# A change to a kernel

A Trainium2 kernel in raw Bass. Each change is traced through the code before it is run; then its result is given, and at the end why.

## The inputs

From the reference program:

~~~python
D_MODEL = 1024
BATCH = 1
SEQ = 1024
DEPTH = 1
DEC_BATCH = 8
DEC_SEQ = 1
PAST_LEN = 4096
PAGE_SIZE = 128
D_MIX = D_MODEL
NSA_WIDTH = D_MIX // 2
SSM_WIDTH = D_MIX - NSA_WIDTH
HEAD_DIM = 64
N_HEADS = NSA_WIDTH // HEAD_DIM
N_KV = 2
GQA = N_HEADS // N_KV
KV_WIDTH = N_KV * HEAD_DIM
N_BRANCH = 3
CMP_BLOCK = 32
SEL_BLOCK = 64
CMP_PER_SEL = SEL_BLOCK // CMP_BLOCK
N_SEL = 16
WINDOW = 512
WIN_QBLOCK = 128
SEL_QCHUNK = 32
SSM_GROUP = 16
N_SSM_GROUPS = SSM_WIDTH // SSM_GROUP
SSM_STATE = 64
N_BUCKETS = 32
MAX_DISTANCE = 128
N_MEM = 256
MEM_HEADS = 4
MEM_HEAD_DIM = 128
MEM_WIDTH = MEM_HEADS * MEM_HEAD_DIM
D_FF = -(-(8 * D_MODEL) // (3 * 256)) * 256
EPS = 1e-6
NEG = -1e30
TINY = 1e-30
FORCE = 1e4
SCALE = HEAD_DIM ** -0.5
MEM_SCALE = MEM_HEAD_DIM ** -0.5
OFF_KVC = NSA_WIDTH
OFF_KVS = OFF_KVC + 2 * KV_WIDTH
OFF_KVW = OFF_KVS + 2 * KV_WIDTH
OFF_GATE = OFF_KVW + 2 * KV_WIDTH
OFF_U = OFF_GATE + N_HEADS * N_BRANCH
IN_COLS = OFF_U + SSM_WIDTH
~~~

The reference program's inputs, by name, type and shape:

~~~text
x_prompt: float32 [1, 1024, 1024]
x_sample: float32 [8, 1, 1024]
cache_kv_cmp: float32 [1, 320, 128, 2, 2, 64]
cache_kv_sel: float32 [1, 320, 128, 2, 2, 64]
cache_kv_win: float32 [1, 8, 512, 2, 2, 64]
state_ssm_re: float32 [1, 8, 32, 64]
state_ssm_im: float32 [1, 8, 32, 64]
cache_mem_kv: float32 [1, 8, 256, 2, 4, 128]
page_table: int32 [8, 32]
mem_prompt: float32 [1, 256, 1024]
w_in: float32 [1, 1024, 1816]
w_out: float32 [1, 1024, 1024]
norm_g: float32 [1, 6, 1024]
grp_norm_g: float32 [1, 1024]
cmp_pos: float32 [1, 2, 32, 64]
cmp_proj: float32 [1, 2, 64, 64]
rel_bias: float32 [32, 8]
ssm_a_re: float32 [1, 32, 64]
ssm_a_im: float32 [1, 32, 64]
ssm_b_re: float32 [1, 32, 64, 16]
ssm_b_im: float32 [1, 32, 64, 16]
ssm_c_re: float32 [1, 32, 16, 64]
ssm_c_im: float32 [1, 32, 16, 64]
ssm_d: float32 [1, 512]
ssm_log_dt: float32 [1, 32]
glu_w: float32 [1, 512, 512]
glu_b: float32 [1, 512]
mem_norm_g: float32 [1, 1024]
xq: float32 [1, 1024, 512]
xkv: float32 [1, 1024, 1024]
xo: float32 [1, 512, 1024]
ffn_wi: float32 [1, 1024, 5632]
ffn_wo: float32 [1, 2816, 1024]
~~~

## The kernel

This version passes the check below. Parts that the changes do not touch are left out, as marked.

~~~python
from contextlib import ExitStack
from math import log, pi
import numpy as np
import concourse.bass as bass
from concourse import mybir
F32 = mybir.dt.float32
F32R = mybir.dt.float32r
I32 = mybir.dt.int32
U32 = mybir.dt.uint32
ALU = mybir.AluOpType
ACT = mybir.ActivationFunctionType
X = mybir.AxisListType.X
P = 128
D = 1024
KD = D // P
T = 1024
NT = T // P
DB = 8
TC = T + DB
# ... lines 20 to 49 left out
XH = 4
NM = 256
EPS = 1e-6
TINY = 1e-30
SC = HD ** -0.5
NEG = -1e30 / SC
FLOOR = -1e20 / SC
XSC = P ** -0.5
# ... lines 58 to 91 left out
TAIL = [("glu", 0), ("gT", 0), ("gT", 1), ("gT", 2)] + [("n0", i) for i in range(4)]
TAIL += [("glu", 1), ("gT", 3)] + [("n0", i) for i in range(4, NT)]
TAIL += [("wT", b) for b in range(DB)] + [("gT", 4), "wS", ("gT", 5), ("glu", 2), "wP", ("gT", 6), "wO", ("gT", 7), ("glu", 3)]
TAIL += [("gT", n) for n in range(8, 2 * DB)]
KV_AT = {4: 1, 8: 2, 13: 3, 18: 5, 22: 6, 26: 7}
# ... lines 97 to 102 stand in the diff
        if i <= NT:
            order.append((f"b{n}", i))
        if i == 1:
            order.append(("rs", n))
        if i >= LAG:
            order.append((f"f{n}", i - LAG))
    return order
def psum_plan():
    order = ["par"] + [("n1", i) for i in range(NT + 1)] + ["C", "h0"]
    order += [("in", m, c) for m in range(4, 6) for c in range(2)]
    order += [("mn", i) for i in range(2)]
    order += [("in", m, c) for m in range(6, 8) for c in range(2)]
    order += [("mk", c) for c in range(8)]
    order += [("SA", 0)]
    for j in range(NPAIR):
        order += ([("SA", j + 1)] if j + 1 < NPAIR else []) + [("SB", j)]
# ... lines 119 to 124 left out
    order += ["ys", "st"] + [("sst", q) for q in range(4)]
    n = len(attention_units())
    for a in range(n + AHEAD + 1):
        if a < n:
            order.append(("SC", a))
        if AHEAD <= a < n + AHEAD:
            order.append(("TR", a - AHEAD))
        if a > AHEAD:
            order.append(("PV", a - AHEAD - 1))
        order += BETWEEN.get(a, [])
    for key in TAIL:
        order += [key + (0,), key + (1,)] if key[0] == "glu" else [key]
    order += ["gS"] + [("ss", c) for c in range(2)] + ["gP", "gO", "oT0", "oT1"]
    order += [("n0", NT)]
    order += [("wo", m, c) for m in range(8) for c in range(2)]
# ... lines 140 to 150 stand in the diff
        if item[0] == "o":
            order += [("wf", item[1], item[2] + n, c) for n in range(2) for c in range(2)]
        else:
            order += [item + (c,) for c in range(2)]
    order += [("b3", i) for i in range(NT + 1)]
    return {k: n for n, k in enumerate(order)}
def hymba_step(nc, x_prompt, x_sample, cache_kv_cmp, cache_kv_sel, cache_kv_win, state_ssm_re, state_ssm_im,
               cache_mem_kv, page_table, mem_prompt, w_in, w_out, norm_g, grp_norm_g, cmp_pos, cmp_proj,
               rel_bias, ssm_a_re, ssm_a_im, ssm_b_re, ssm_b_im, ssm_c_re, ssm_c_im, ssm_d, ssm_log_dt,
               glu_w, glu_b, mem_norm_g, xq, xkv, xo, ffn_wi, ffn_wo,
               y_prompt, y_sample, p_kv_cmp, p_kv_sel, p_kv_win, p_ssm_re, p_ssm_im, p_mem_kv,
               s_kv_cmp, s_kv_sel, s_kv_win, s_ssm_re, s_ssm_im):
    U = psum_plan()
    AT = attention_units()
    ctx = ExitStack()
    with ctx:
        def sb(name, shape, dt=F32):
            return ctx.enter_context(nc.sbuf_tensor(name, shape, dt))
        def sem(name):
            return ctx.enter_context(nc.semaphore(name))
# ... lines 171 to 182 left out
        st = sb("st", [P, 64])
# ... lines 184 to 202 left out
        A = sb("A", [P, 49504])
        def at(first, *shape):
            n = int(np.prod(shape))
            v = A[:, first:first + n]
            if len(shape) == 2:
                v = v.rearrange("p (a b) -> p a b", b=shape[1])
            elif len(shape) == 3:
                v = v.rearrange("p (a b c) -> p a b c", b=shape[1], c=shape[2])
            elif len(shape) == 4:
                v = v.rearrange("p (a b c d) -> p a b c d", b=shape[1], c=shape[2], d=shape[3])
            return v
# ... lines 214 to 231 left out
        NS = 4
# ... lines 233 to 273 left out
        BT = at(18464, NH, T)
# ... lines 275 to 309 left out
        yT = at(37152, KD, TC)
        q2T = at(26720, XH, TC)
        mkv = at(30848, 2, D)
        mkT = at(46432, XH, NM)
        grow = at(45408, D)
        tb = at(45408, 4, D)
        ysum = [None, at(18496, TC), at(45408, TC)]
# ... lines 317 to 330 stand in the diff
        hL = exact("hL", 9216, KD, TC)
        hRaw = exact("hRaw", 9216, KD, TC, dt=F32)
        gH = exact("gH", 26720, FG, TC)
        gL = exact("gL", 26720 + FG * TC, FG, TC)
        gRaw = exact("gRaw", 26720 + FG * TC, FG, TC, dt=F32)
        wRaw = exact("wRaw", 33056, NS, KD * P, dt=F32)
        mAH = exact("mAH", 44896, 4, TC)
        mSH = exact("mSH", 22624, 4, TC)
        mH = [mAH[:, k] for k in range(4)] + [mSH[:, k] for k in range(4)]
        mRaw = [None] + [exact(f"mS{k}", 10208 + k * TC, TC, dt=F32) for k in range(4)]
        mAL = exact("mAL", 14336, 4, TC)
        mL = [mAL[:, k] for k in range(4)] + [exact(f"mSL{k}", 10208 + k * TC, TC) for k in range(4)]
# ... lines 343 to 347 left out
        def slot(key):
            s = U[key] % 4
            return PS[:, 2 * s:2 * s + 2, :].rearrange("p a b -> p (a b)")
        def chunked(key):
            s = U[key] % 4
# ... lines 353 to 358 stand in the diff
        w_loaded = [sem(f"w_loaded{s}") for s in range(NS)]
        consts = sem("consts")
        params = sem("params")
        x_in = [sem(f"x_in{s}") for s in range(NT + 1)]
# ... lines 363 to 373 left out
        y_sum = sem("y_sum")
        mem_stat = sem("mem_stat")
        on_stat = sem("on_stat")
        oF_ready = sem("oF_ready")
# ... lines 378 to 384 stand in the diff
        rt_ready = sem("rt_ready")
        kv_stored = [sem(f"kv_stored{s}") for s in range(2)]
        kv_ready = sem("kv_ready")
        prod_ready = sem("prod_ready")
# ... lines 389 to 426 left out
        grow_in = sem("grow_in")
        res_stat = sem("res_stat")
        res_sum = sem("res_sum")
        res_norm = sem("res_norm")
# ... lines 431 to 438 stand in the diff
        m_lo = sem("m_lo")
        ms_hi = sem("ms_hi")
        ms_lo = sem("ms_lo")
        mt_hi = sem("mt_hi")
# ... lines 443 to 455 left out
        def full(eng, key):
            eng.wait_ge(filled, U[key] + 1)
        def read_out(eng, key):
            eng.wait_ge(emptied[U[key] % 4], U[key] // 4 + 1)
        def free(ins, key):
            ins.then_inc(emptied[U[key] % 4], 1)
        class Own:
            def __init__(self, eng, s):
                self.eng, self.sem, self.n = eng, s, 0
            def step(self, ins):
                ins.then_inc(self.sem, 1)
                self.n += 1
            def settle(self):
                self.eng.wait_ge(self.sem, self.n)
            def then(self, ins):
                self.step(ins)
                self.settle()
        stream = []
        wi_, wo_ = w_in[0], w_out[0]
        def weights_in(m):
            c0 = m * P if m < 4 else OFF_U + (m - 4) * P
            stream.append((wi_[:, c0:c0 + P], KD, ("in", m, 1)))
        for m in range(4, 8):
            weights_in(m)
        for m in range(8):
            stream.append((xkv[0][:, m * P:(m + 1) * P], KD, ("mk", m)))
        first_q = len(stream)
        for m in range(4):
            weights_in(m)
        first_glu = len(stream)
        for m in range(2):
            stream.append((glu_w[0][:, m * P:(m + 1) * P], 4, ("glu", m, 1)))
        for m in range(2, 4):
            stream.append((glu_w[0][:, m * P:(m + 1) * P], 4, ("glu", m, 1)))
        first_wo = len(stream)
        for m in range(8):
# ... lines 492 to 497 stand in the diff
        first_ffn = len(stream)
        for item in ffn:
            if item[0] == "o":
                tiles = group_tiles(item[1])
                src = ffn_wo[0][tiles[0] * P:(tiles[-1] + 1) * P, item[2] * P:(item[2] + 2) * P]
                stream.append((src, len(tiles), None))
            else:
                c0 = item[1] * P + (DFF if item[0] == "u" else 0)
                stream.append((ffn_wi[0][:, c0:c0 + P], KD, None))
# ... lines 507 to 517 left out
        def _(sp):
            for i in range(NT + 1):
                c0, n = token_tile(i)
                src = x_prompt[0, c0:c0 + n, :] if i < NT else x_sample[:, 0, :]
                sp.dma_start(xin[0:n, i, :], src).then_inc(x_in[i], 16)
            def state_parameters():
                with nc.allow_non_contiguous_dma(reason="rows of 16 numbers"):
                    for part, src in enumerate((ssm_b_re, ssm_b_im)):
                        sp.dma_start(braw[:, part], src[0].rearrange("(j a) p i -> (a p) j i", a=2)).then_inc(b_in, 16)
# ... lines 527 to 529 left out
                for part, src in enumerate((state_ssm_re, state_ssm_im)):
                    sp.dma_start(h0row[0:DB, part], src[0].rearrange("b g p -> b (g p)")).then_inc(c_in, 16)
            def past_parameters():
                with nc.allow_non_contiguous_dma(reason="page numbers, one for each compressed block"):
                    for b in range(DB):
                        sp.dma_start(ptc[:, b:b + 1], bass.AP(page_table.tensor, b * NPAGE, [[1, NPAGE], [0, 4], [1, 1]])).then_inc(pt_in, 16)
                sp.dma_start(ptrow[:, :], bass.AP(page_table.tensor, 0, [[NPAGE, DB], [0, NH], [1, NPAGE]])).then_inc(pt_in, 16)
                for n in range(4):
                    for c in range(2):
                        sp.dma_start(posP[32 * n:32 * n + 32, c * P:(c + 1) * P].rearrange("l (g d) -> l g d", g=2),
                                     bass.AP(cmp_pos.tensor, c * CB * HD, [[HD, CB], [0, NKV], [1, HD]])).then_inc(pos_in, 16)
                sp.wait_ge(pblk_zero, 1)
                for c in range(2):
                    for h in range(2):
                        sp.dma_start(pblk[64 * h:64 * h + 64, c, 64 * h:64 * h + 64], cmp_proj[0, c]).then_inc(pos_in, 16)
            for it, (src, kt, _) in enumerate(stream):
                if it == 2:
                    state_parameters()
                    full(sp, ("n1", 1))
                    sp.dma_start(mrow, mem_prompt[0].rearrange("(i p) d -> p i d", p=P)).then_inc(mem_in, 16)
                if it == NS:
                    past_parameters()
                if it == first_q:
# ... lines 553 to 558 stand in the diff
                    sp.wait_ge(rows_saved, 64)
                    for b in range(DB):
                        sp.dma_start(bass.AP(s_kv_win.tensor, b * WIN * 256, [[256, WIN - 1], [1, 256]]),
                                     bass.AP(cache_kv_win.tensor, (b * WIN + 1) * 256, [[256, WIN - 1], [1, 256]])).then_inc(win_stored, 16)
                    sp.dma_start(bass.AP(s_kv_win.tensor, (WIN - 1) * 256, [[WIN * 256, DB], [1, 256]]), win_row).then_inc(win_stored, 16)
                    full(sp, ("SC", len(AT) - 1))
                elif it >= NS and not first_glu < it < first_glu + NS:
                    full(sp, stream[it - NS][2])
                if it == first_glu + 2:
                    sp.wait_ge(win_stored, 16 * (DB + 1))
                    for b in range(DB):
                        rows = s_kv_win[0, b].rearrange("(p r) c g d -> p r c (g d)", r=4)
                        sp.dma_start(wK[:, b], rows[:, :, 0]).then_inc(nbuf_in, 16)
                        sp.dma_start(wV[:, b], rows[:, :, 1]).then_inc(nbuf_in, 16)
                cols_ = src.shape[1]
                ring_slot = wRaw[:, it % NS] if it in split_number else wring[:, it % NS].rearrange("p k n -> p (k n)")
                sp.dma_start(ring_slot[:, 0:kt * cols_]
                             .rearrange("p (k n) -> p k n", n=cols_),
                             src.rearrange("(k p) n -> p k n", p=P)).then_inc(w_loaded[it % NS], 16)
        @block.tensor
        def _(pe):
            item = [0]
            def open_(key):
                if U[key] >= 4:
                    pe.wait_ge(emptied[U[key] % 4], U[key] // 4)
                return slot(key)
            def mm(out, lhsT, rhs, start=True, stop=True):
                return nc.tensor.matmul(out, lhsT=lhsT, rhs=rhs, start=start, stop=stop, skip_group_check=True)
            def tr(out, in_):
                b, n = in_.base_partition(), in_.shape[0]
                return nc.tensor.transpose(out, in_, ident[b:b + n, b:b + n])
# ... lines 590 to 592 left out
            def next_weights():
                it = item[0]
                item[0] += 1
                pe.wait_ge(w_loaded[it % NS], 16 * (it // NS + 1))
# ... lines 597 to 624 left out
            tr(s[:, 128:128 + NPAIR], drow[0:NPAIR]).then_inc(filled, 1)
# ... lines 626 to 684 left out
            for j in range(NPAIR):
# ... lines 686 to 693 left out
                mm(s[:, 528:528 + NC], Tm[j % 2], U2[:, j]).then_inc(filled, 1)
# ... lines 695 to 707 left out
            mm(s[0:32, 32:32 + P], csum[:, 1], pblk[:, 1]).then_inc(filled, 1)
# ... lines 709 to 732 left out
            tr(s[0:32, 0:P], H[:, NC].rearrange("p a j -> p (a j)")).then_inc(filled, 1)
# ... lines 734 to 739 left out
            def compressed_branch(key):
# ... lines 741 to 749 left out
                elif key[0] == "sP":
# ... lines 751 to 754 left out
                    mm(s[:, P:2 * P], summ[:, b, P:2 * P], pblk[:, 1]).then_inc(filled, 1)
# ... lines 756 to 763 left out
                elif key == "sps":
                    pe.wait_ge(pc_ready, 1)
                    s = open_(key)
                    mm(s[0:64, 0:P], same[:, :], Pc[0:64]).then_inc(filled, 1)
                elif key == "scT":
                    s = open_(key)
                    tr(s[:, 0:64], Pc[0:64]).then_inc(filled, 1)
# ... lines 771 to 776 left out
                elif key == "ix1":
                    pe.wait_ge(phys_ready, 1)
                    s = open_(key)
                    tr(s[0:SLOTS, 0:64], phys[0:64, 0:SLOTS]).then_inc(filled, 1)
                elif key == "ix2":
                    read_out(pe, "ix1")
                    s = open_(key)
                    mm(s[0:SL, 0:64], spread[:, :], p15[0:SLOTS]).then_inc(filled, 1)
# ... lines 785 to 955 left out
            def residual(n):
# ... lines 957 to 959 left out
                for i in range(NT + 1 + LAG):
# ... lines 961 to 969 left out
                    if i >= LAG:
# ... lines 971 to 974 left out
                        for k in range(KD):
                            ins = tr(s[:, k * P:k * P + r], tb[0:r, t % 4, k * P:(k + 1) * P])
# ... lines 977 to 986 left out
            for h in range(XH):
                for i in range(2):
                    ins = tr(s[:, (2 * h + i) * P:(2 * h + i + 1) * P], mkv[:, i, h * P:(h + 1) * P])
            ins.then_inc(filled, 1)
# ... lines 991 to 1025 stand in the diff
                    s = open_(("XS", i))
                    for h in range(XH):
                        ins = mm(s[:, h * NM:(h + 1) * NM], q2T[:, h, i * P:(i + 1) * P], mkT[:, h])
# ... lines 1029 to 1035 stand in the diff
                    ins.then_inc(filled, 1)
                if i >= 3:
                    t = i - 3
                    read_out(pe, ("XT", t))
                    s = open_(("XO", t))
                    for h in range(XH):
                        for c in range(2):
# ... lines 1043 to 1049 stand in the diff
            residual(2)
            pe.wait_ge(h_lo, NT + 1)
            for it, tile in enumerate(ffn):
                pe.wait_ge(w_lo, NWO + it + 1)
                wh, wl = wH[it % 2], wL[it % 2]
# ... lines 1055 to 1083 left out
        def _(pool):
# ... lines 1085 to 1117 left out
            g.tensor_copy(dtrow[0:NPAIR].rearrange("j (a p) -> j a p", a=2),
                          dt2[:, :].unsqueeze(2).to_broadcast([NPAIR, 2, 64])).then_inc(consts, 1)
# ... lines 1120 to 1194 left out
            def gather(n):
                b, gg = n // 2, n % 2
                col = b * 8 + 4 * gg
                pool.indirect_dma_start(out=gring[n % 3][0:SL], out_offset=None, in_=pool_s,
                                        in_offset=bass.IndirectOffsetOnAxis(ap=line[:, col:col + 1], axis=0))\
# ... lines 1200 to 1207 left out
                pool.wait_ge(vs_ready, n - 2)
                gather(n)
            full(pool, ("gT", 2 * DB - 1))
            pool.wait_ge(vs_ready, 2 * DB)
# ... lines 1212 to 1227 stand in the diff
                dst = y_prompt[0, i * P:(i + 1) * P] if i < NT else y_sample[:, 0]
                pool.dma_start(dst, x1[0:n, i]).then_inc(stored, 16)
            pool.wait_ge(stored, 16 * (NT + 1))
            pool.wait_ge(mkv_out, 16)
# ... lines 1232 to 1237 left out
        def _(act):
            own = Own(act, act_own)
            a_ = nc.scalar
            def f(out, in_, func=ACT.Copy, **kw):
                return a_.activation(out, in_, func, **kw)
# ... lines 1243 to 1251 left out
            act.dma_start(drow[0:NPAIR].rearrange("j (l c) -> j l c", l=L4),
                          bass.AP(ssm_d.tensor, 0, [[32, NPAIR], [0, L4], [1, 32]])).then_inc(params, 16)
            act.wait_ge(consts, 4)
            def mean_square(i):
# ... lines 1256 to 1258 left out
                f(st[0:n, 16 + i:17 + i], st[0:n, i:i + 1], ACT.Sqrt, scale=1.0 / D, bias=eps_c[0:n]).then_inc(rt_ready, 1)
# ... lines 1260 to 1262 left out
            f(prm[:, 0], cols[:, 104:120], ACT.Exp).then_inc(s5_fun, 1)
            act.wait_ge(s5_arg, 2)
            f(prm[:, 2], prm[:, 1], ACT.Exp).then_inc(s5_fun, 1)
# ... lines 1266 to 1268 left out
            for i in range(2):
                own.then(f(junk2, mrow[:, i], ACT.Square, accum_out=st[:, i:i + 1]))
                f(st[:, 16 + i:17 + i], st[:, i:i + 1], ACT.Sqrt, scale=1.0 / D, bias=eps_c[:, :]).then_inc(mem_stat, 1)
# ... lines 1272 to 1311 left out
            for i in range(NT + 1):
# ... lines 1313 to 1319 left out
                f(kvst[0:n, i % 2, 0:KVC], slot(("kv", i))[0:n, 0:KVC]).then_inc(kv_ready, 1)
# ... lines 1321 to 1346 left out
            act.sem_inc(states_staged, 1)
# ... lines 1348 to 1353 left out
            act.sem_inc(states_staged, 1)
            def softmax_rows(n, src_ready, stat, x, s, scale=SC):
                act.wait_ge(src_ready, n)
                f(x, x, ACT.Exp, bias=st[0:s, 33:34], scale=scale, accum_out=st[0:s, 34:35]).then_inc(stat, 1)
# ... lines 1358 to 1374 left out
            def weights_hi(n):
                item, it = split[n]
                act.wait_ge(w_loaded[it % NS], 16 * (it // NS + 1))
# ... lines 1378 to 1380 left out
                f(parts_at(n)[0][:, 0:size], wRaw[:, it % NS, 0:size]).then_inc(w_hi, 1)
# ... lines 1382 to 1393 left out
            for a in range(n_at + AHEAD + 1):
# ... lines 1395 to 1398 left out
                if a < n_at and br == 0:
                    act.wait_ge(c_raw, i + 1)
                    f(Pm[:, a % NPM, 0:NH * nk], Pm[:, a % NPM, 0:NH * nk], ACT.Exp, scale=SC).then_inc(exp_ready, 1)
                elif a < n_at:
                    r = a % 8 + (40 if br == 2 and i >= 4 else 0)
                    read_out(act, ("SC", a))
                    f(Pm[:, a % NPM, 0:nk], Pm[:, a % NPM, 0:nk], ACT.Exp, bias=st[:, r:r + 1], scale=-1.0,
                      accum_out=st[:, 16 + a % 8:17 + a % 8]).then_inc(exp_ready, 1)
# ... lines 1407 to 1416 left out
            def glu_out(m):
                for c in range(2):
                    key = ("glu", m, c)
                    full(act, key)
                    if c == 0:
                        ins = f(oF[:, m, 0:2 * CH].rearrange("p (a n) -> p a n", a=2), chunked(key), ACT.Sigmoid,
                                bias=cols[:, 64 + m:65 + m])
# ... lines 1424 to 1426 left out
            def output_square(i):
# ... lines 1428 to 1430 left out
                f(st[0:n, c + 1:c + 2], st[0:n, c:c + 1], ACT.Sqrt, scale=1.0 / 512, bias=eps_c[0:n]).then_inc(on_stat, 1)
# ... lines 1432 to 1459 left out
            for c in range(2):
                key = ("ss", c)
                full(act, key)
                if c == 0:
                    ins = f(RS[:, 0:2 * CH].rearrange("p (a n) -> p a n", a=2), chunked(key), ACT.Sqrt,
                            scale=1.0 / 512, bias=eps_c[:, :])
# ... lines 1466 to 1471 left out
            for k in range(4):
                f(mH[k][:, 0:T].rearrange("p (i t) -> p i t", t=P), oNT[:, :, k]).then_inc(m_hi, 1)
# ... lines 1474 to 1486 left out
            f(mAH[:, :, T:TC], oST).then_inc(mt_hi, 1)
# ... lines 1488 to 1491 left out
            def gained_out(stage, n, m):
# ... lines 1493 to 1508 left out
                act.sem_inc(y_sq, 1)
            def residual(n):
# ... lines 1511 to 1522 left out
                free(f(st[0:DB, 16 + NT:17 + NT], slot(("rs", n))[0:DB, NT:NT + 1], ACT.Sqrt, scale=1.0 / D,
                       bias=eps_c[0:DB]), ("rs", n))
                def scaled(i):
# ... lines 1526 to 1529 left out
                    f(tb[0:r, i % 4], x1[0:r, i], scale=st[0:r, 25 + i % 4:26 + i % 4]).then_inc(res_norm, 1)
                for i in range(NT + 1):
# ... lines 1532 to 1534 left out
                    f(st[0:r, 48 + i:49 + i], st[0:r, 32 + i:33 + i], ACT.Sqrt, scale=1.0 / D,
                      bias=eps_c[0:r]).then_inc(res_stat2, 1)
# ... lines 1537 to 1544 left out
            def last_residual():
                full(act, ("wf", NGRP - 1, 7, 1))
                act.dma_start(grow, bass.AP(norm_g.tensor, 5 * D, [[0, P], [1, D]])).then_inc(grow_in, 16)
                for i in range(NT + 1):
                    r = token_tile(i)[1]
                    full(act, ("b3", i))
                    own.then(f(junkR[0:r], slot(("b3", i))[0:r], ACT.Square, accum_out=st[0:r, i:i + 1]))
                    f(st[0:r, 16 + i:17 + i], st[0:r, i:i + 1], ACT.Sqrt, scale=1.0 / D, bias=eps_c[0:r]).then_inc(res_stat, 1)
            residual(1)
            full(act, "mT")
# ... lines 1555 to 1571 stand in the diff
                    for h in range(XH):
# ... lines 1573 to 1584 stand in the diff
            for it, item in enumerate(ffn):
                if it + 1 < FFN_ITEMS:
                    weights_hi(NWO + it + 1)
                n = item[1] % FG
                if item[0] == "g":
# ... lines 1590 to 1593 left out
                    free(f(gRaw[:, n, 2 * CH:TC], chunked(item + (1,))[:, 0], ACT.Silu), item + (1,))
                elif item[0] == "u":
# ... lines 1596 to 1599 left out
        def _(dve):
# ... lines 1601 to 1626 left out
            def normalise(i):
# ... lines 1628 to 1630 left out
                v.tensor_scalar(xin[0:n, i], xin[0:n, i], st[0:n, 32 + i:33 + i], None, ALU.mult).then_inc(xn_ready, 1)
# ... lines 1632 to 1657 left out
            dve.sem_inc(s5_arg, 1)
# ... lines 1659 to 1702 left out
            for i in range(2):
                dve.wait_ge(mem_stat, i + 1)
                own.then(v.reciprocal(st[:, 32 + i:33 + i], st[:, 16 + i:17 + i]))
                v.tensor_scalar(mrow[:, i], mrow[:, i], st[:, 32 + i:33 + i], None, ALU.mult).then_inc(mem_norm, 1)
# ... lines 1707 to 1723 left out
            def states_in(m):
# ... lines 1725 to 1732 left out
                v.tensor_copy(uS[:, m], uTm[:, m % 2, T:TC]).then_inc(uT_ready, 1)
# ... lines 1734 to 1747 left out
            dve.sem_inc(s5_built, 1)
# ... lines 1749 to 1751 left out
            dve.sem_inc(u_moved, 1)
# ... lines 1753 to 1823 left out
            dve.sem_inc(s5_states, 1)
            dve.sem_inc(hs_ready, 1)
# ... lines 1826 to 1851 left out
            dve.sem_inc(y_ready, 1)
            def softmax_in(out, x, bias, release=None):
# ... lines 1854 to 1858 left out
                v.tensor_scalar(st[0:64, 33:34], st[0:64, 32:33], -SC, None, ALU.mult).then_inc(pw_raw, 1)
# ... lines 1860 to 1864 left out
            def weigh_line(n):
# ... lines 1866 to 1869 left out
                tt(r, r, posB.rearrange("p r (c d) -> p (r c) d", c=2).unsqueeze(2)
                   .to_broadcast([P, 2 * ROWS, NKV, HD])).then_inc(weighted, 1)
            def add_line(n):
# ... lines 1873 to 1880 left out
                if k == 3:
                    read_out(dve, key)
                    dve.sem_inc(summ_ready, 1)
            def compressed_branch(key):
# ... lines 1885 to 1891 left out
                elif key == "sps":
# ... lines 1893 to 1915 left out
                    v.tensor_reduce(phys[0:64, 0:SLOTS], onehot[0:64], X, ALU.add).then_inc(phys_ready, 1)
                elif key == "ix2":
# ... lines 1918 to 1920 left out
                    dve.sem_inc(line_ready, 1)
# ... lines 1922 to 1932 left out
            for a in range(n_at + AHEAD + 1):
# ... lines 1934 to 1948 left out
                if a < n_at:
# ... lines 1950 to 1971 left out
                    else:
                        bias = BT[:, h, x0 + k0:x0 + k0 + nk]
                        if br == 2 and i >= 4:
                            own.then(v.tensor_tensor_reduce(out=Pm[:, a % NPM, 0:P], in0=s[:, 0:P], in1=far[:, h],
                                                            scale=-SC, scalar=start, op0=ALU.add, op1=ALU.min,
                                                            accum_out=mx))
                            start, done, bias = mx, P, bias[:, P:]
                        free(v.tensor_tensor_reduce(out=Pm[:, a % NPM, done:nk], in0=s[:, done:nk], in1=bias, scale=-SC,
                                                    scalar=start, op0=ALU.add, op1=ALU.min,
                                                    accum_out=mx if not done else st[:, 40 + r:41 + r]), key)
# ... lines 1982 to 2020 left out
            def output_scale(i):
# ... lines 2022 to 2025 left out
                v.tensor_scalar(src, src, st[0:n, c + 2:c + 3], None, ALU.mult).then_inc(on_ready, 1)
# ... lines 2027 to 2074 left out
            dve.sem_inc(oF_ready, 1)
# ... lines 2076 to 2081 left out
            def weights_lo(n):
                item, it = split[n]
# ... lines 2084 to 2086 left out
                tt(wl[:, 0:size], wRaw[:, it % NS, 0:size], wh[:, 0:size], ALU.subtract).then_inc(w_lo, 1)
# ... lines 2088 to 2120 left out
            tt(mAL[:, :, T:TC], oST, mAH[:, :, T:TC], ALU.subtract).then_inc(m_lo, 1)
# ... lines 2122 to 2133 left out
            def residual(n):
# ... lines 2135 to 2140 left out
                def add(i):
# ... lines 2142 to 2147 left out
                    dve.sem_inc(res_sum, 1)
                def inverse(i):
# ... lines 2150 to 2153 left out
                    v.reciprocal(st[0:r, 25 + i % 4:26 + i % 4], st[0:r, 48 + i:49 + i]).then_inc(res_inv, 1)
# ... lines 2155 to 2175 left out
            def last_residual():
                dve.wait_ge(grow_in, 16)
                for i in range(NT + 1):
# ... lines 2179 to 2181 left out
                    own.then(v.reciprocal(st[0:r, 9 + i % 2:10 + i % 2], st[0:r, 16 + i:17 + i]))
                    if i >= 2:
                        dve.wait_ge(out_ready, i - 1)
                    free(v.scalar_tensor_tensor(dtmp[0:r, i % 2], slot(key)[0:r], st[0:r, 9 + i % 2:10 + i % 2], grow[0:r],
                                                ALU.mult, ALU.mult), key)
                    read_out(dve, key)
                    tt(x1[0:r, i], x1[0:r, i], dtmp[0:r, i % 2], ALU.add).then_inc(out_ready, 1)
            residual(1)
# ... lines 2190 to 2208 stand in the diff
                    full(dve, key)
                    b0 = 4 * (i % 3)
                    own.then(v.tensor_reduce(st[:, 32 + b0:36 + b0], slot(key).rearrange("p (h n) -> p h n", h=XH), X, ALU.max))
                    v.tensor_scalar(st[:, b0:b0 + 4], st[:, 32 + b0:36 + b0], -XSC, None, ALU.mult).then_inc(px_raw, 1)
                if 1 <= i <= NT:
# ... lines 2214 to 2216 left out
                    own.then(v.reciprocal(st[:, 48 + b0:52 + b0], st[:, 16 + b0:20 + b0]))
                    px = Px[:, t % 3].rearrange("p (h n) -> p h n", h=XH)
                    tt(px, px, bcast(st[:, 48 + b0:52 + b0], [P, XH, NM])).then_inc(px_ready, 1)
                if i >= 3:
                    t = i - 3
# ... lines 2222 to 2227 stand in the diff
            weights_lo(NWO)
            for it, item in enumerate(ffn):
                if it + 1 < FFN_ITEMS:
                    weights_lo(NWO + it + 1)
                if item[0] == "u":
                    n = item[1] % FG
                    for c in range(2):
# ... lines 2235 to 2238 left out
                        else:
                            w, s = gRaw[:, n, 2 * CH:TC], chunked(item + (1,))[:, 0]
# ... lines 2241 to 2243 left out
                    dve.sem_inc(g_prod, 1)
# ... lines 2245 to 2283 left out
~~~

## The check

Each version is built for the chip and then run in the instruction-level simulator with its race detector on. The run must end, and the outputs must be finite and agree with the reference within bounds. A version can fail by a data race, a semaphore race, a deadlock, NaN or inf, wrong values, a read of memory that it has not written, or a refusal by the build. The simulator fills memory that was never written with NaN and refuses most reads of bytes that still belong to an earlier tile. The race detector takes semaphore waits and drains, with what follows from them, as order. Queue order serves between TensorE's matmuls and transposes, except in the row-tile case below; on another engine it does not order a compute instruction's write after an earlier compute instruction's read, whatever the distance. It also counts as data races, when nothing orders them, two engines on one PSUM bank and 32-partition quadrant, reads included; two matmuls from different row tiles of one tiling mode into one bank and quadrant; and two Pool instructions in which different Q7 cores both read or both write the same 16 partitions, the cores being counted from each operand's start partition. A wait on an engine's compute instruction covers its earlier compute instructions. Most reads of SBUF or PSUM bytes last written under another tensor's name are refused, padding included.

## Change 1, to the kernel above

~~~diff
--- before.py
+++ after.py
@@ -97,6 +97,8 @@
 def unit_number(i, h, br):
     return i * (2 * NH + 1) + (2 * h + br if br else 0)
 LAG = 3
+SAMPLE_MEM = {0: ["xR"], NT: ["xS"], NT + 2: ["xP", "xO", "xD"]}
+MEM_SUMS = {3: [0], 4: [1], 5: [2, 3], 6: [4, 5], 7: [6, 7]}
 def residual_plan(n):
     order = []
     for i in range(NT + 1 + LAG):
@@ -140,11 +142,11 @@
     order += residual_plan(1)
     order += ["mT"]
     order += [("xq", m, c) for m in range(4) for c in range(2)]
-    order += [("xT", b) for b in range(DB)] + ["xS", "xP", "xO"]
     for i in range(NT + 3):
         order += [("XS", i)] if i < NT else []
         order += [("XT", i - 2)] if 2 <= i < NT + 2 else []
         order += [("XO", i - 3)] if i >= 3 else []
+        order += SAMPLE_MEM.get(i, [])
     order += [("xo", m, c) for m in range(8) for c in range(2)]
     order += residual_plan(2)
     for item in ffn_items():
@@ -317,14 +319,16 @@
         ysq = [None, at(19528, 2, TC), at(46440, 2, TC)]
         Px = at(10272, 3, XH * NM)
         PTx = at(13344, 2, XH * NM)
-        kst = [at(c, 2, 512) for c in (14368, 15392, 10272, 11296, 12320, 13344)]
-        NKB = 6
-        qxz = at(16416, XH, DB, 32)
+        kst = [at(c, 2, 512) for c in (14368, 15392, 16416, 41248, 42272, 43296, 44320, 45408)]
+        qB = at(37152, DB, XH * P)
+        kq = [at(47456, 2, XH, P), at(48480, 2, XH, P)]
+        sMem = at(17760, 2, DB * XH)
+        qrow = at(17824, XH * P)
+        oMem = at(47456, 2 * XH * P)
         mrow = at(0, 2, D)
         memT = at(2048, KD, NM)
         mkv_new = at(8224, 2, D)
         Vm = at(18464, DB, 2, 512)
-        kTm = at(37152, DB, XH, NM)
         Pxs = at(17440, NM)
         PTxs = at(17440 + 256, 2, 32)
         hH = exact("hH", 18464, KD, TC)
@@ -353,6 +357,7 @@
             return PS[:, 2 * s:2 * s + 2, 0:CH]
         bias_dram = nc.dram_tensor("bias_by_distance", [NH, VL], F32, kind="Internal").ap()
         win_row = nc.dram_tensor("new_window_row", [DB, 256], F32, kind="Internal").ap()
+        q_row = nc.dram_tensor("sample_memory_queries", [DB, XH * P], F32, kind="Internal").ap()
         sel_row = nc.dram_tensor("new_selected_row", [DB, 256], F32, kind="Internal").ap()
         filled = sem("filled")
         emptied = [sem(f"emptied{s}") for s in range(4)]
@@ -378,7 +383,6 @@
         mkv_out = sem("mkv_out")
         mkv_in = sem("mkv_in")
         weighted = sem("weighted")
-        qxz_zero = sem("qxz_zero")
         b_in = sem("b_in")
         c_in = sem("c_in")
         xn_ready = sem("xn_ready")
@@ -431,8 +435,15 @@
         mem_in = sem("mem_in")
         mem_norm = sem("mem_norm")
         vm_in = sem("vm_in")
-        kst_in = [sem(f"kst_in{s}") for s in range(NKB)]
-        qxz_ready = sem("qxz_ready")
+        kst_in = [sem(f"kst_in{s}") for s in range(DB)]
+        qrow_ready = sem("qrow_ready")
+        qrow_out = sem("qrow_out")
+        qB_in = sem("qB_in")
+        kq_ready = sem("kq_ready")
+        kq_summed = sem("kq_summed")
+        sx_raw = sem("sx_raw")
+        sx_ready = sem("sx_ready")
+        oMem_ready = sem("oMem_ready")
         px_raw = sem("px_raw")
         px_ready = sem("px_ready")
         m_hi = sem("m_hi")
@@ -492,6 +503,7 @@
             stream.append((wo_[:, m * P:(m + 1) * P], KD, ("wo", m, 1)))
         for m in range(4):
             stream.append((xq[0][:, m * P:(m + 1) * P], KD, ("xq", m, 1)))
+        first_xo = len(stream)
         for m in range(8):
             stream.append((xo[0][:, m * P:(m + 1) * P], 4, ("xo", m, 1)))
         ffn = ffn_items()
@@ -553,6 +565,12 @@
                     sp.wait_ge(s5_built, 1)
                     sp.wait_ge(u_moved, 1)
                     sp.dma_start(wkv, wi_[:, NH * HD:OFF_U].rearrange("(k p) n -> p k n", p=P)).then_inc(wkv_in, 16)
+                if it == first_xo + NS:
+                    sp.wait_ge(qrow_ready, 1)
+                    sp.dma_start(q_row, qrow[0:DB]).then_inc(qrow_out, 16)
+                    sp.wait_ge(qrow_out, 16)
+                    sp.dma_start(qB.rearrange("p b c -> p (b c)"),
+                                 bass.AP(q_row.tensor, 0, [[0, P], [1, DB * XH * P]])).then_inc(qB_in, 16)
                 if it - NS in split_number:
                     sp.wait_ge(w_lo, split_number[it - NS] + 1)
                 elif it == first_glu:
@@ -991,35 +1009,42 @@
             for i in range(NT - 3, NT + 1):
                 read_out(pe, ("f1", i))
             dense("xq", range(4), [KD], lambda k: hT[:, k])
-            for b in range(DB):
-                pe.wait_ge(kst_in[b % NKB], 16 * (b // NKB + 1))
-                s = open_(("xT", b))
-                for h in range(XH):
+            def sample_memory(key):
+                if key == "xR":
+                    for m in range(XH):
+                        read_out(pe, ("xq", m, 1))
+                    s = open_(key)
+                    for h in range(XH):
+                        ins = tr(s[0:DB, h * P:(h + 1) * P], q2T[:, h, T:TC])
+                    ins.then_inc(filled, 1)
+                elif key == "xS":
+                    pe.wait_ge(kq_summed, DB)
+                    s = open_(key)
                     for i in range(2):
-                        ins = tr(s[:, (2 * h + i) * P:(2 * h + i + 1) * P], kst[b % NKB][:, i, h * P:(h + 1) * P])
-                ins.then_inc(filled, 1)
-            for b in range(DB - 4, DB):
-                read_out(pe, ("xT", b))
-            pe.wait_ge(qxz_ready, 1)
-            s = open_("xS")
-            for b in range(DB):
-                for h in range(XH):
-                    ins = mm(s[0:32, 0:NM], qxz[:, h, b], kTm[:, b, h], b + h == 0, b + h == DB + XH - 2)
-            ins.then_inc(filled, 1)
-            pe.wait_ge(px_ready, 1)
-            s = open_("xP")
-            for i in range(2):
-                ins = tr(s[:, i * 32:(i + 1) * 32], Pxs[0:32, i * P:(i + 1) * P])
-            ins.then_inc(filled, 1)
-            read_out(pe, "xP")
-            pe.wait_ge(vm_in, 16 * DB)
-            s = open_("xO")
-            for b in range(DB):
-                for h in range(XH):
+                        ins = tr(s[0:32, i * P:(i + 1) * P], sMem[:, i])
+                    ins.then_inc(filled, 1)
+                elif key == "xP":
+                    pe.wait_ge(sx_ready, 1)
+                    s = open_(key)
                     for i in range(2):
-                        ins = mm(s[:, h * DB + b:h * DB + b + 1], Vm[:, b, i, h * P:(h + 1) * P],
-                                 PTxs[:, i, b * XH + h:b * XH + h + 1], i == 0, i == 1)
-            ins.then_inc(filled, 1)
+                        ins = tr(s[:, i * 32:(i + 1) * 32], Pxs[0:32, i * P:(i + 1) * P])
+                    ins.then_inc(filled, 1)
+                elif key == "xO":
+                    read_out(pe, "xP")
+                    pe.wait_ge(vm_in, 16 * DB)
+                    s = open_(key)
+                    for a in range(2):
+                        for i in range(2):
+                            for j in range(4):
+                                ins = mm(s[32 * j:32 * j + 32, a * 512:(a + 1) * 512], PTxs[:, i], Vm[:, 4 * a + j, i],
+                                         i == 0, i == 1)
+                    ins.then_inc(filled, 1)
+                elif key == "xD":
+                    pe.wait_ge(oMem_ready, 1)
+                    s = open_(key)
+                    for n in range(2 * XH):
+                        ins = tr(s[:, n * P:(n + 1) * P], oMem[:, n * P:(n + 1) * P])
+                    ins.then_inc(filled, 1)
             read_out(pe, "mT")
             for i in range(NT + 3):
                 if i < NT:
@@ -1029,7 +1054,7 @@
                     ins.then_inc(filled, 1)
                 if 2 <= i < NT + 2:
                     t = i - 2
-                    pe.wait_ge(px_ready, t + 2)
+                    pe.wait_ge(px_ready, t + 1)
                     s = open_(("XT", t))
                     for c in range(8):
                         ins = tr(s[:, c * P:(c + 1) * P], Px[:, t % 3, c * P:(c + 1) * P])
@@ -1043,7 +1068,9 @@
                             ins = mm(s[:, h * P:(h + 1) * P], mkv[:, c, 512 + h * P:512 + (h + 1) * P],
                                      PTx[:, t % 2, (2 * h + c) * P:(2 * h + c + 1) * P], c == 0, c == 1)
                     ins.then_inc(filled, 1)
-            read_out(pe, "xO")
+                for key in SAMPLE_MEM.get(i, []):
+                    sample_memory(key)
+            read_out(pe, "xD")
             for i in range(NT - 2, NT):
                 read_out(pe, ("XO", i))
             dense("xo", range(8), [4], lambda k: q2T[:, k])
@@ -1212,16 +1239,24 @@
             pool.wait_ge(mkv_out, 16)
             pool.dma_start(mkv, p_mem_kv[0, 0].rearrange("(i p) c h d -> p i (c h d)", p=P)).then_inc(mkv_in, 16)
             full(pool, ("wo", 7, 1))
-            g.memset(qxz, 0.0).then_inc(qxz_zero, 1)
             for b in range(DB):
-                if b >= NKB:
-                    full(pool, ("xT", b - NKB))
+                if b == 3:
+                    full(pool, ("b1", NT))
+                if b == 7:
+                    full(pool, ("f1", NT))
                 kv = cache_mem_kv[0, b].rearrange("(i p) c h d -> p i c (h d)", p=P)
-                pool.dma_start(kst[b % NKB], kv[:, :, 0]).then_inc(kst_in[b % NKB], 16)
+                pool.dma_start(kst[b], kv[:, :, 0]).then_inc(kst_in[b], 16)
             full(pool, ("xq", XH - 1, 1))
             for b in range(DB):
                 kv = cache_mem_kv[0, b].rearrange("(i p) c h d -> p i c (h d)", p=P)
                 pool.dma_start(Vm[:, b], kv[:, :, 1]).then_inc(vm_in, 16)
+            pool.wait_ge(qB_in, 16)
+            for b in range(DB):
+                pool.wait_ge(kst_in[b], 16)
+                if b >= 2:
+                    pool.wait_ge(kq_summed, b - 1)
+                g.tensor_tensor(kq[b % 2].rearrange("p i h d -> p i (h d)"), kst[b],
+                                qB[:, b].unsqueeze(1).to_broadcast([P, 2, XH * P]), ALU.mult).then_inc(kq_ready, 1)
             for i in range(NT + 1):
                 n = token_tile(i)[1]
                 pool.wait_ge(out_ready, i + 1)
@@ -1555,17 +1590,27 @@
             free(f(mkT.rearrange("p h n -> p (h n)"), slot("mT")), "mT")
             for m in range(4):
                 dense_out("xq", m, q2T[:, m])
-            for b in range(DB):
-                full(act, ("xT", b))
-                free(f(kTm[:, b].rearrange("p h n -> p (h n)"), slot(("xT", b))), ("xT", b))
-            act.wait_ge(px_raw, 1)
-            free(f(Pxs[0:32], slot("xS")[0:32, 0:NM], ACT.Exp, bias=st[0:32, 33:34], scale=XSC,
-                   accum_out=st[0:32, 34:35]), "xS")
-            full(act, "xP")
-            free(f(PTxs.rearrange("p a c -> p (a c)"), slot("xP")[:, 0:64]), "xP")
-            for i in range(NT + 2):
+            def sample_memory(key):
+                if key == "xR":
+                    full(act, key)
+                    f(qrow[0:DB], slot(key)[0:DB, 0:XH * P]).then_inc(qrow_ready, 1)
+                    act.wait_ge(qrow_ready, 1)
+                    act.sem_inc(emptied[U[key] % 4], 1)
+                elif key == "xS":
+                    act.wait_ge(sx_raw, 1)
+                    free(f(Pxs[0:32], slot(key)[0:32, 0:NM], ACT.Exp, bias=st[0:32, 45:46], scale=XSC,
+                           accum_out=st[0:32, 46:47]), key)
+                elif key == "xP":
+                    full(act, key)
+                    free(f(PTxs.rearrange("p a c -> p (a c)"), slot(key)[:, 0:64]), key)
+                elif key == "xO":
+                    full(act, key)
+                    f(oMem, slot(key)).then_inc(oMem_ready, 1)
+                    act.wait_ge(oMem_ready, 1)
+                    act.sem_inc(emptied[U[key] % 4], 1)
+            for i in range(NT + 3):
                 if i < NT:
-                    act.wait_ge(px_raw, i + 2)
+                    act.wait_ge(px_raw, i + 1)
                     if i >= 3:
                         full(act, ("XT", i - 3))
                     b0 = 4 * (i % 3)
@@ -1573,12 +1618,14 @@
                         ins = f(Px[:, i % 3, h * NM:(h + 1) * NM], slot(("XS", i))[:, h * NM:(h + 1) * NM], ACT.Exp,
                                 bias=st[:, b0 + h:b0 + h + 1], scale=XSC, accum_out=st[:, 16 + b0 + h:17 + b0 + h])
                         free(ins, ("XS", i)) if h == XH - 1 else own.step(ins)
-                if i >= 2:
+                if 2 <= i < NT + 2:
                     t = i - 2
                     full(act, ("XT", t))
                     if t >= 2:
                         full(act, ("XO", t - 2))
                     free(f(PTx[:, t % 2], slot(("XT", t))), ("XT", t))
+                for key in SAMPLE_MEM.get(i, []):
+                    sample_memory(key)
             residual(2)
             act.wait_ge(mkv_out, 16)
             weights_hi(NWO)
@@ -2190,19 +2237,22 @@
             for m in range(4):
                 for c in range(2):
                     read_out(dve, ("xq", m, c))
-            dve.wait_ge(qxz_zero, 1)
-            for h in range(XH):
-                own.step(v.tensor_copy(qxz[:, h].rearrange("p b c -> p (b c)")[:, h::36], q2T[:, h, T:TC]))
-            own.settle()
-            dve.sem_inc(qxz_ready, 1)
-            full(dve, "xS")
-            own.then(v.tensor_reduce(st[0:32, 32:33], slot("xS")[0:32, 0:NM], X, ALU.max))
-            v.tensor_scalar(st[0:32, 33:34], st[0:32, 32:33], -XSC, None, ALU.mult).then_inc(px_raw, 1)
-            read_out(dve, "xS")
-            own.then(v.reciprocal(st[0:32, 36:37], st[0:32, 34:35]))
-            v.tensor_scalar(Pxs[0:32], Pxs[0:32], st[0:32, 36:37], None, ALU.mult).then_inc(px_ready, 1)
-            full(dve, "xO")
-            free(v.tensor_copy(q2T[:, :, T:TC], slot("xO")[:, 0:32].rearrange("p (h b) -> p h b", h=XH)), "xO")
+            def sample_memory(key):
+                if key == "xS":
+                    full(dve, key)
+                    own.then(v.tensor_reduce(st[0:32, 44:45], slot(key)[0:32, 0:NM], X, ALU.max))
+                    v.tensor_scalar(st[0:32, 45:46], st[0:32, 44:45], -XSC, None, ALU.mult).then_inc(sx_raw, 1)
+                elif key == "xP":
+                    read_out(dve, "xS")
+                    own.then(v.reciprocal(st[0:32, 47:48], st[0:32, 46:47]))
+                    v.tensor_scalar(Pxs[0:32], Pxs[0:32], st[0:32, 47:48], None, ALU.mult).then_inc(sx_ready, 1)
+                elif key == "xD":
+                    full(dve, key)
+                    for a in range(2):
+                        for h in range(XH):
+                            c = a * (XH * P + 4 * XH) + h * (P + 1)
+                            ins = v.tensor_copy(q2T[:, h, T + 4 * a:T + 4 * a + 4], slot(key)[:, c:c + 109:36])
+                            free(ins, key) if a and h == XH - 1 else own.step(ins)
             for i in range(NT + 3):
                 if i < NT:
                     key = ("XS", i)
@@ -2222,6 +2272,11 @@
                     key = ("XO", t)
                     full(dve, key)
                     free(v.tensor_copy(q2T[:, :, t * P:(t + 1) * P], slot(key)[:, 0:512].rearrange("p (h n) -> p h n", h=XH)), key)
+                for b in MEM_SUMS.get(i, []):
+                    dve.wait_ge(kq_ready, b + 1)
+                    v.tensor_reduce(sMem[:, :, XH * b:XH * (b + 1)], kq[b % 2], X, ALU.add).then_inc(kq_summed, 1)
+                for key in SAMPLE_MEM.get(i, []):
+                    sample_memory(key)
             for m in range(1, 8):
                 add_squares(2, m)
             residual(2)
~~~

### Trace

1. Hunks in diff order.
- Plan tables: `SAMPLE_MEM` and `MEM_SUMS` are added.
- `psum_plan`: the eight `xT` keys go; `xR`, `xS`, `xP`, `xO`, `xD` are placed inside the `XS/XT/XO` loop.
- Buffers in `A`: `kst` becomes 8 buffers, `kst[2]` to `kst[7]` at new offsets; `qB`, `kq`, `sMem`, `qrow`, `oMem` are new; `qxz` and `kTm` go. `Px`, `PTx`, `Pxs`, `PTxs` are unchanged.
- DRAM: `q_row` [8, 512].
- Semaphores: `qxz_*` removed; `qrow_*`, `qB_in`, `kq_*`, `sx_*`, `oMem_ready` added; `kst_in` has 8.
- SP: at `first_xo + NS`, the bounce from `qrow` to `q_row` to `qB`.
- PE: `sample_memory`, `px_ready` threshold `t + 1`, `read_out(pe, "xD")`.
- Pool: guards for `kst`, then eight multiplies into `kq`.
- ACT: `sample_memory`, `px_raw` threshold `i + 1`, loop to `NT + 3`.
- DVE: `sample_memory`, and reductions of `kq` into `sMem`.

2. PSUM order. For i = 0 the plan gives XS0, xR; i = 1 XS1; i = 2 XS2, XT0; i = 3 XS3, XT1, XO0; i = 8 XT6, XO5, xS; i = 10 XO7, xP, xO, xD. PE opens in the same sequence. Each new key is released once: `xR` and `xO` by `act.sem_inc(emptied...)` after a wait on the copy's own semaphore, `xS` and `xP` by `free`, and `xD` by the last of eight copies. The counts match the plan.

3. Thresholds. The old `px_raw` and `px_ready` carried one extra increment from the sample path, which now uses `sx_raw` and `sx_ready`. So `i + 1` and `t + 1` are right: XS0 waits for 1, and XT7 waits for 8.

4. Extents in `A` (49504 columns).
- `kst[0]` 14368 to 15392, `[1]` to 16416, `[2]` to 17440, `Pxs` to 17696, `PTxs` to 17760, `sMem` to 17824, `qrow` to 18336, below `Vm` at 18464.
- `qB` 37152 to 41248; `kst[3]` to `[6]` 41248 to 45344; `kst[7]` 45408 to 46432; `mkT` to 47456; `kq` 47456 to 49504, exactly the end.
- `oMem` shares `kq[0]`, 47456 to 48480.
- `Px` is 10272 to 13344. `PTx` is `at(13344, 2, XH * NM)`, with XH * NM = 1024, so `PTx[:, 0]` is 13344 to 14368 and `PTx[:, 1]` is 14368 to 15392.
`PTx[:, 1]` and `kst[0]` are therefore the same columns on all 128 partitions, which step 6 follows.

5. Could Pool's DMAs hit live data at their issue? `kst[3]` to `[6]` lie in `yT`, and `full(pool, ("b1", NT))` comes first, after the last transpose group of residual 1's first half. `kst[7]` lies in `tb[0]` and waits for `full(pool, ("f1", NT))`, after PE's last transposes of `tb`. `kst[0]` to `[2]` follow `full(pool, ("wo", 7, 1))`, the guard that covered 14368 and 15392, and `qxz` at 16416, before. These hold at the issue.

6. Does anything order Pool's use of `kst[0]` before ACT's first write of `PTx[:, 1]`? ACT writes it at i = 3, t = 1: `free(f(PTx[:, t % 2], slot(("XT", t))), ("XT", t))`. ACT's waits up to there are `px_raw` 4, `full(("XT", 0))` and `full(("XT", 1))`; the `XO` wait starts only at t = 2.
- XT1 on PE waits for `px_ready` 2, which DVE raises at i = 2 with t = 1.
- `px_raw` 4 is raised by DVE at the start of i = 3.
- DVE's first wait on Pool's product is `dve.wait_ge(kq_ready, b + 1)` from `MEM_SUMS` key 3, at the end of i = 3, after that `px_raw`.
- XT1's slot was last freed by ACT or DVE work on earlier keys. xR is freed by ACT's copy alone and needs neither `qB_in` nor `kq_ready`.
Nothing on ACT's path at i = 3 leads back to `kq_ready` 1.

7. Is there an order the other way that makes Pool finish first? Pool reads `kst[0]` in `g.tensor_tensor(kq[b % 2]..., kst[b], qB[:, b]...)` only after `qB_in` reaches 16. That needs xR at i = 0, ACT's copy to `qrow`, SP's DMA to `q_row`, the wait on `qrow_out`, and a second DMA of 128 broadcast rows. The Trainium skill's DMA page puts roughly 2 µs of fixed cost on each transfer, and the engine side needs only three short iterations to reach i = 3. ACT has no wait on any link of that chain after `qrow_ready`. Pool has no wait that holds its read behind the `PTx` write either. So the read of `kst[0]` and the write of `PTx[:, 1]` are unordered, and timing favours the write landing first.

8. The DMA into `kst[0]` increments only `kst_in[0]`, waited for by Pool alone; the printed ACT and PE lines never wait for it. Before the change PE waited `kst_in[b % NKB]` and transposed it under `xT` ahead of the loop, and ACT's `full(act, ("xT", b))` then put every later `PTx` write behind that. Removing `xT` removed this edge, so DMA write against ACT write is unordered as well.

9. Is t = 3 safe? XT3 needs `px_ready` 4, raised by DVE at i = 4, which follows its `kq_ready` 1 wait at the end of i = 3. So only the first write, t = 1, is open; one is enough. `kst[1]` starts at 15392, just beyond `PTx`, and stays clear.

10. Remaining places.
- `kq` reuse: Pool waits `kq_summed` b - 1 for b >= 2, so kq[0] at b = 2 waits for sum 0. Closed.
- `oMem` over `kq[0]`: xS waits `kq_summed` 8, and xO comes later on PE. Closed by `pe.wait_ge(kq_summed, DB)`.
- `ysq[2]` and `ysum[2]` over `kq`, `oMem`, `kst[7]`: the `xo` outputs come after PE's xD, which reads `oMem` last.
- `st` columns 44 to 47 lie between 43 and 48, outside the softmax columns.
- xD indexing: the wanted column is a·512 + h·128 + 32j + 4(4a + j) + h = 528a + 129h + 36j, equal to `c` plus steps of 36; the largest slice end is 528 + 387 + 109 = 1024. Right.
- xO: four 32-column tiles over full-K operands, each in its own quadrant, with starts cleared per bank and quadrant. No row tiles differ.
- Deadlock: SP reaches the bounce after loading xo items 0 to 3, before `full(("xo", 0, 1))`; `qrow_ready` needs only i = 0. No cycle.

11. The fault is the shared range 14368 to 15392: ACT's `PTx` write at i = 3 and Pool's `kst[0]` read have no semaphore path between them on any schedule, so the detector should report a race. Corrupted scores for sample row 0 would follow but rank behind it. The forecast is a data race on `PTx[:, 1]` against `kst[0]`.

Verdict before the run: it fails with a data race (chance of passing: 4 in 100).

### Result

The version failed with a data race.

~~~text
RaceCondition: Single-core race (core 0)
WRITE(A) without proper synchronization with prior op READ(A) which is PE instruction #4475, but this WRITE is only synchronized with PE instructions through #4470.
Prior Instruction I-6071 :  PE Matmult out=[dt.float32@PS_set+3840:[[4096, 128], [1, 256]]] in=[dt.float32@A_set+47200:[[49504, 128], [1, 256]], dt.float32@A_set+29816:[[49504, 128], [1, 128]]] start_tensor_calc=True stop_tensor_calc=True tile_size=(128, 128) tile_position=(0, 0)  update:S[filled]++1
Current Instruction I-13789 : ACT Activation wait:S[filled]>=666 out=[dt.float32@A_set+29816:[[49504, 128], [1, 688]]] in=[dt.float32@PS_set+1024:[[4096, 128], [512, 2], [1, 344]], 0, 1, 0] func=ActivationFunctionType.Copy  update:S[emptied1]++1
~~~

## Trying a fix

The PE read is XS0's last matmul: 47200 is `mkT[:, 3]`, 29816 is `q2T[:, 3]` from column 0. The current ACT instruction, waiting for `filled` 666, copies group ("xq", 3, 0) from slot 1 into those 688 columns. XS0 in slot 3 is two groups later; its `open_` waits only for slot 3's previous owner, ("xq", 2, 0). So PE may read queries before ACT writes them. The removed `pe.wait_ge(qxz_ready, 1)` had supplied that order; the new `read_out` loop sits in xR, behind XS0. A repair must wait for the xq copies before XS0, on PE, the reader. Steps 4 to 8 found a second open range, `PTx[:, 1]` over `kst[0]`: ACT must also wait for Pool's first product before its t = 1 write.

~~~diff
--- before.py
+++ after.py
@@ -1012,6 +1012,4 @@
             def sample_memory(key):
                 if key == "xR":
-                    for m in range(XH):
-                        read_out(pe, ("xq", m, 1))
                     s = open_(key)
                     for h in range(XH):
@@ -1047,4 +1045,7 @@
                     ins.then_inc(filled, 1)
             read_out(pe, "mT")
+            for m in range(XH):
+                for c in range(2):
+                    read_out(pe, ("xq", m, c))
             for i in range(NT + 3):
                 if i < NT:
@@ -1624,4 +1625,6 @@
                     if t >= 2:
                         full(act, ("XO", t - 2))
+                    if t == 1:
+                        act.wait_ge(kq_ready, 1)
                     free(f(PTx[:, t % 2], slot(("XT", t))), ("XT", t))
                 for key in SAMPLE_MEM.get(i, []):
~~~

PE now passes every xq copy before XS0 and xR, and ACT's first `PTx[:, 1]` write follows Pool's read of `kst[0]` and, through it, that buffer's DMA. `kq_ready` 1 needs xR at i = 0, SP's bounce and earlier Pool work, none of which needs ACT's i = 3, so no cycle arises; later increments follow the counted one on Pool. No space total changes. The remaining risk is another overlap of the moved buffers with users in left-out lines. Chance of passing: 82 in 100.

The patched version passed the check.

The run bears out the `q2T` cause and its cure: the loop stands before `("XS", 0)`, and the check passes (the patched version was not run on a chip). It waits for second chunks too, more than `("XS", 0)` needs, though `xR` needs them next. ACT's `kq_ready` wait closes the `PTx[:, 1]` range by reading, but no run tested it alone.

## Why change 1 failed

A slot's `open_` orders a group only behind the release of the slot's previous owner and what that release follows, not behind the copies still due from other slots. Before the change DVE raised `qxz_ready` after `read_out(dve, ("xq", m, c))` for all m and c; the `open_` waits of the removed `xT` keys ordered those copies too. By the Trainium skill's overview page, engines synchronise only through semaphores, so a chip could compute prompt scores from stale queries (not run).

The trace in hindsight. The verdict, a data race, was right, but for another pair. Steps 6 to 8 decided it on `PTx[:, 1]` against `kst[0]`; the message names `q2T`.

Step 11, "The fault is the shared range 14368 to 15392", is false for this report. Step 8 followed the `kst_in` and `full` waits lost with `xT`, but not the `open_` waits of the `xT` keys or the removed `qxz_ready` wait.

The `kst[0]` overlap does stand in the failing version's printed code: ACT's write at i = 3 has no path from `kq_ready`. The message does not test it.

To carry over. When a block between a producer and a later consumer is removed or moved, list every wait in it and check the first consumer left behind on each engine, counting which earlier key its slot reuse really covers.
